# A change to a kernel

A Trainium2 kernel in Tile. Each change is traced through the code before it is run; then its result is given, and at the end why.

## The inputs

From the reference program:

~~~python
D_MODEL = 1024
BATCH = 1
SEQ = 512
DEPTH = 1
GRID_W = 64
CTX_LEN = 256
BLK = 128
WINDOW = 128
ROPE_BASE = 10000.0
EPS = 1e-6
NEG = -1e30
A_HEADS = 8
A_KV = 2
A_DH = 64
B_GROUPS = 4
B_DG = 64
B_CHUNK = 128
C_HEADS = 4
C_DQ = 32
C_DV = 64
D_MIX = A_HEADS * A_DH + B_GROUPS * B_DG + C_HEADS * C_DV
OFF_AQ = 0
OFF_AK = OFF_AQ + A_HEADS * A_DH
OFF_AV = OFF_AK + A_KV * A_DH
OFF_BU = OFF_AV + A_KV * A_DH
OFF_BV = OFF_BU + B_GROUPS * B_DG
OFF_CQ = OFF_BV + B_GROUPS * B_DG
OFF_CK = OFF_CQ + C_HEADS * 2 * C_DQ
OFF_CV = OFF_CK + C_HEADS * 2 * C_DQ
D_IN = OFF_CV + C_HEADS * C_DV
MOE_GROUPS = 4
MOE_PER_GROUP = 4
N_EXPERTS = MOE_GROUPS * MOE_PER_GROUP
MOE_TOPK = 2
D_EXPERT = 512
DEPTH_2 = 2
N_MEM = 256
HEAD_DIM = 64
SWA_HEADS = 8
SWA_KV_HEADS = 2
SWA_GROUP = SWA_HEADS // SWA_KV_HEADS
SB_HEADS = 8
SB_BLOCK = 128
HGRN_HEAD_DIM = 128
HGRN_HEADS = D_MODEL // HGRN_HEAD_DIM
HGRN_CHUNK = 32
XA_HEADS = 4
XA_HEAD_DIM = D_MODEL // XA_HEADS
CONV_WIDTH = 3
def setup_inputs(seed=0):
    out = dict(first_inputs(seed))
    for name, value in second_inputs(seed + 1).items():
        if name != "x":
            out[name + "_2"] = value
    return out
def setup_inputs(seed=0):
    import zlib
    import numpy as np
    out = dict(_drawn_inputs(seed))
    spreads = {}
    factors = {'b_ada': 3.379,
     'g_mix': 8.0,
     'sink': 8.0,
     'bs_tok': 8.0,
     'g_tok': 8.0,
     'lam_q1': 64.0,
     'lam_k1': 6.348,
     'lam_q2': 8.0,
     'lam_k2': 8.0,
     'g_sub': 8.0,
     'g_ffn': 8.0,
     'b_rg': 8.0,
     'b_re': 8.0,
     'g_final': 3.455,
     'norm_cross_2': 8.0,
     'norm_mem_2': 8.0,
     'swa_q_norm_2': 8.0,
     'swa_k_norm_2': 8.0,
     'swa_sinks_2': 33.208,
     'hgrn_o_norm_2': 19.678,
     'xa_q_norm_2': 8.0,
     'xa_k_norm_2': 8.0,
     'norm_ffn_2': 4.41,
     'ffn_conv_b_2': 4.557}
    for name, (base, spread) in spreads.items():
        noise = np.random.default_rng([zlib.crc32(name.encode()), seed]).standard_normal(out[name].shape)
        drawn = base * np.exp(spread * noise) if base else spread * noise
        out[name] = __import__('jax').numpy.asarray(drawn.astype(out[name].dtype))
    for name, factor in factors.items():
        out[name] = (out[name] * factor).astype(out[name].dtype)
    return out
~~~

## The kernel

This version passes the check below. Parts that the changes do not touch are left out, as marked.

~~~python
import itertools
import math
from contextlib import ExitStack, contextmanager
import numpy as np
import concourse.bass as bass
import concourse.tile as tile
from concourse import mybir
F32 = mybir.dt.float32
F32R = mybir.dt.float32r
BF = mybir.dt.bfloat16
I32 = mybir.dt.int32
AF = mybir.ActivationFunctionType
OP = mybir.AluOpType
AX = mybir.AxisListType
PSUM = bass.MemoryType.PSUM
DRAM = bass.MemoryType.DRAM
D = 1024
S = 512
EPS = 1e-6
NEG = -1e30
CAP = 128
NOVER = 7
# ... lines 23 to 32 stand in the diff
        while done < n:
            if self.cur is None:
                self.cur = [*self.piece(), 0]
            hi, lo, at = self.cur
            m = min(4 - at, n - done)
            yield done, m, hi[:, at:at + m], lo[:, at:at + m]
            done += m
            self.cur = None if at + m == 4 else [hi, lo, at + m]
class K:
    def __init__(self, tc, a, es):
        self.tc, self.nc, self.a = tc, tc.nc, a
        p = lambda n, b, **kw: es.enter_context(tc.tile_pool(name=n, bufs=b, **kw))
        self.cst, self.pc, self.sm = p("cst", 1), None, None
        self.stg = p("stg", 3)
        self.whl = p("whl", 3)
        self.t8 = p("t8", 13)
        self.t2 = p("t2", 8)
        self.ps = p("ps", 4, space=PSUM)
        self.pm = p("pm", 4, space=PSUM)
        self.dr = p("dr", 1, space=DRAM)
        self.aside, self.aside_in_lin = None, 0
        self.ordered, self.tail = False, None
        self.kv, self.kvd, self.memr = {}, {}, None
        self.lo_engine = self.nc.vector
        self.consts()
    SETS = {"Ln": "natural_log_exp_and_others", "Exp": "natural_log_exp_and_others", "Silu": "silu_and_others",
            "Sigmoid": "sigmoid_and_others", "Sin": "trig_and_small", "Gelu_apprx_tanh": "gelu_apprx_tanh_and_others"}
    def act(self, out, in_, func, **kw):
        tc, nc = self.tc, self.nc
        name = str(func).split(".")[-1]
        want = self.SETS.get(name)
        if want is None:
            return nc.scalar.activation(out, in_, func, **kw)
        nosync = lambda i, prev: tc.add_manual_dep(
            i, prev.name, mybir.DependencyInfo(mybir.DependencyClass.NoSync, mybir.DependencyReason.DATA),
            reason="table set")
        if want != self.set_now:
            ld = nc.scalar.preload_act_table_set(want)
            for i in self.set_users:
                nosync(ld.ins, i)
            self.set_now, self.set_load, self.set_users = want, ld.ins, []
        r = nc.scalar.activation(out, in_, func, **kw)
        nosync(r.ins, self.set_load)
        self.set_users.append(r.ins)
        return r
    def after(self, i, prev):
        self.tc.add_manual_dep(i.ins, prev.ins.name, mybir.DependencyInfo(mybir.DependencyClass.NoSync, mybir.DependencyReason.DATA),
                               reason="order")
    def mm(self, *args, **kw):
        return self.queued(self.nc.tensor.matmul(*args, **kw))
    def tr(self, *args):
        return self.queued(self.nc.tensor.transpose(*args))
    def queued(self, i):
        if self.ordered:
            if self.tail is not None:
                self.after(i, self.tail)
            self.tail = i
        else:
            self.tail = None
        return i
    @contextmanager
    def in_order(self, on=True):
        was, self.ordered = self.ordered, on
        yield
# ... lines 97 to 109 left out
    def pack(self, name, queue=None):
        n = sum(w for _, w in PACKS[name])
        t = self.pc.tile([128, n], F32, name="c_" + name, tag="pack")
        (queue or self.nc.scalar).dma_start(t, self.a[name])
        at = {}
# ... lines 115 to 117 left out
    def consts(self):
# ... lines 119 to 121 left out
        self.ones = self.cst.tile([128, 128], F32, name="ones")
        nc.gpsimd.memset(self.ones, 1.0)
# ... lines 124 to 127 left out
        for l in range(2):
            c = self.colt[:, COLMAP[f"xa_kn{l}"]:COLMAP[f"xa_kn{l}"] + 2]
            nc.vector.tensor_scalar(c, c, 1 / 16, None, op0=OP.mult)
    def col(self, name, i=0):
        at = COLMAP[name] + i
        return self.colt[:, at:at + 1]
    def bank(self, dt=F32, shape=(128, 512)):
        return self.ps.tile(list(shape), dt, name="bk", tag="bk")
    def ms(self, dt=F32, shape=(128, 512)):
        return self.pm.tile(list(shape), dt, name="ms", tag="ms")
    def big(self, shape, dt=F32, name="b8"):
        return self.t8.tile([128] + list(shape), dt, name=name, tag="b8")
    def two(self, shape=(512,), dt=F32, name="b2"):
        return self.t2.tile([128] + list(shape), dt, name=name, tag="b2")
    def step(self):
        if self.aside is not None:
            aside, self.aside = self.aside, None
            self.aside = aside if next(aside, "end") != "end" else None
# ... lines 146 to 148 left out
    def load_piece(self, ap):
        nc = self.nc
        for _ in range(self.aside_in_lin):
            self.step()
        st = self.stg.tile([128, 4, 512], F32, name="stage", tag="st")
        nc.sync.dma_start(st, ap)
        hi = self.whl.tile([128, 4, 512], F32R, name="whi", tag="whi")
        lo = self.whl.tile([128, 4, 512], F32R, name="wlo", tag="wlo")
        nc.scalar.activation(hi, st, AF.Copy)
        self.lo_engine.tensor_tensor(lo, st, hi, op=OP.subtract)
        return hi, lo
# ... lines 160 to 162 left out
    def lin(self, *args, **kw):
        for _ in self.lin_steps(*args, **kw):
            pass
    def lin_steps(self, st, ngroups, kt, lhs, evac, weights_move=False, blocks=4, n=512, extra=None, first_k=True, late=()):
        nc = self.nc
        for g in range(ngroups):
            ps = [self.bank() for _ in range(blocks)]
            for k0, cnt, whi, wlo in st.chunks(kt):
# ... lines 171 to 197 left out
    def rstd(self, ps, scale, n=512, out=None):
        nc = self.nc
        m = self.two(name="ms_")[:, :n]
        nc.vector.tensor_scalar(m, ps, scale, EPS, op0=OP.mult, op1=OP.add)
        return self.root(m, n, out)
    def root(self, m, n=512, out=None):
        nc = self.nc
        r = self.two(name="rstd")[:, :n] if out is None else out
# ... lines 206 to 208 left out
        nc.scalar.activation(q, r, AF.Square)
# ... lines 210 to 212 left out
    def norm_r(self, xs, n=512):
        nc = self.nc
        acc = self.two(name="sqa")[:, :n]
        for k in range(8):
            if k == 0:
                nc.scalar.activation(acc, xs(k), AF.Square)
            else:
                sq = self.two(name="sq")[:, :n]
                nc.scalar.activation(sq, xs(k), AF.Square)
                if k < 7:
                    nc.vector.tensor_tensor(acc, acc, sq, op=OP.add)
        ps = self.ms()[:, :n]
        self.mm(ps, self.ones, acc, start=True, stop=False)
        self.mm(ps, self.ones, sq, start=False, stop=True)
        return self.rstd(ps, 1.0 / D, n)
    def norm_parts(self, xs, gain, n, shift, r):
        nc = self.nc
        per = 2048 // n
        his, los = ([self.big([per, n], F32R, name=f"h{w}") for _ in range(8 // per)] for w in ("hi", "lo"))
        def make(ks):
            for k in ks:
# ... lines 234 to 239 left out
    def norm_late(self, gain, tokens=False, again=None):
        nc = self.nc
        his = [self.big([4, 512], F32R, name="hhi") for _ in range(2)]
        los = [self.big([4, 512], F32R, name="hlo") for _ in range(2)]
        n = 1 if again is None else 2
        acc = [self.two(name="sqa") for _ in range(n)]
        for k in range(8):
# ... lines 247 to 249 left out
            sq = self.two(name="sq") if k or n > 1 else acc[0]
            nc.scalar.activation(sq, x, AF.Square)
            for i in range(n):
                if i:
                    nc.vector.scalar_tensor_tensor(acc[i], sq, again[:, k:k + 1], acc[i] if k else sq, op0=OP.mult,
                                                   op1=OP.add if k else OP.bypass)
                elif k:
                    (nc.gpsimd if n > 1 else nc.vector).tensor_tensor(acc[0], acc[0], sq, op=OP.add)
                elif n > 1:
                    nc.gpsimd.tensor_copy(acc[0], sq)
        rs, ts = [], []
        both = self.big([2, 512], F32, name="rnorms") if n > 1 else None
        for i in range(n):
            t = self.ms()
            self.mm(t, self.ones, acc[i], start=True, stop=True)
# ... lines 265 to 270 left out
            self.rstd(t, 1.0 / D, out=r)
            if i:
                nc.vector.tensor_tensor(r, r, rs[0], op=OP.mult)
            rs.append(r)
            if tokens:
                p = self.ms()[:, :4]
                for b in range(4):
                    self.mm(p[:, b:b + 1], acc[i][:, b * 128:(b + 1) * 128], self.ones[:, 0:1], start=True, stop=True)
# ... lines 279 to 288 left out
                ts.append(v)
# ... lines 290 to 297 left out
        nc.vector.scalar_tensor_tensor(q, v, -0.5, q, op0=OP.mult, op1=OP.mult)
        nc.vector.scalar_tensor_tensor(v, q, 1.5, r, op0=OP.add, op1=OP.mult)
    def ada_start(self):
        nc = self.nc
        self.mod = self.pc.tile([128, 2, 48], F32, name="mod")
        c2 = self.colt[:, COLMAP["c2"]:COLMAP["c2"] + 16].rearrange("p (k c) -> p k c", c=2)
        self.sc = self.pc.tile([128, 8, 32], F32, name="sc")
        nc.gpsimd.memset(self.sc, 0.0)
        self.act(self.sc[:, :, 0:2], c2, AF.Silu)
    def ada(self, rounds):
        nc = self.nc
        for r in rounds:
            ps = self.ms()
            for k in range(8):
                st = self.stg.tile([128, 4, 512], F32, name="stage", tag="st")
                nc.sync.dma_start(st, self.a["w_ada"][r * 8 + k])
                for j in range(4):
                    self.mm(ps[32 * j:32 * j + 32], self.sc[:, k], st[:, j], start=k == 0, stop=k == 7)
                if k < 7:
                    yield
            row = self.two(name="modr")
            nc.vector.tensor_copy(row, ps)
            t = self.ms()
            for b in range(4):
                self.tr(t[:, b * 128:(b + 1) * 128], row[:, b * 128:(b + 1) * 128], self.ident)
            tv = t.rearrange("p (b j r) -> p j b r", b=4, j=4)
            bias = self.colt[:, COLMAP["b_ada"] + r * 16:COLMAP["b_ada"] + r * 16 + 16]
            for c in range(2 if r == 0 else 1):
                nc.vector.tensor_tensor(self.mod[:, c, r * 16:(r + 1) * 16].rearrange("p (j b) -> p j b", j=4),
                                        tv[:, :, :, c], bias.rearrange("p (j b) -> p j b", j=4), op=OP.add)
            yield
    def gains(self, name, c, chunk):
        g = self.pc.tile([128, 8], F32, name=f"gain_{name}{c}")
        at = COLMAP[name]
        self.nc.vector.scalar_tensor_tensor(g, self.mod[:, c, chunk * 8:chunk * 8 + 8], 1.0, self.colt[:, at:at + 8],
                                            op0=OP.add, op1=OP.mult)
        return g
    def rope(self, out, ps, nh, r, n, cos, sin):
        nc = self.nc
        w = 2 * r * n
        t = self.two(name="rt")[:, :nh * w]
        nc.vector.tensor_tensor(out.rearrange("p (h d) -> p h d", h=nh), ps.rearrange("p (h d) -> p h d", h=nh),
                                cos[:, None, :].to_broadcast([128, nh, w]), op=OP.mult)
        tv = t.rearrange("p (h r s d) -> p h r s d", h=nh, r=r, s=2)
        pv = ps.rearrange("p (h r s d) -> p h r s d", h=nh, r=r, s=2)
        sv = sin.rearrange("p (r s d) -> p r s d", r=r, s=2)
        for e in range(2):
            nc.vector.tensor_tensor(tv[:, :, :, e], pv[:, :, :, 1 - e],
                                    sv[:, None, :, e].to_broadcast([128, nh, r, n]), op=OP.mult)
        nc.gpsimd.tensor_tensor(out, out, t, op=OP.add)
    def flip(self, src, nb, dst, scale=1.0):
        t = self.ms()
        for i in range(nb):
            self.tr(t[:, i * 128:(i + 1) * 128], src[:, i * 128:(i + 1) * 128], self.ident)
        self.nc.scalar.activation(dst, t[:, :nb * 128].rearrange("p (i t) -> p i t", i=nb), AF.Copy, scale=scale)
    def spill_x(self):
        self.xd = self.dr.tile([128, 8, 512], F32, name="xd")
        for i in range(2):
            self.nc.scalar.dma_start(self.xd[:, 4 * i:4 * i + 4], self.xs[i])
    def load_x(self, src=None):
        src = self.xd if src is None else src
        xs = [self.big([4, 512], F32, name=f"x{i}") for i in range(2)]
        for i in range(2):
# ... lines 361 to 367 stand in the diff
        maskA = k1("maskA")
        wsT = k1("wsT").rearrange("p (g q) -> p g q", g=4)
        rows = self.rows
        row = lambda n: rows[:, ROWMAP[n][0]:ROWMAP[n][0] + ROWMAP[n][1]]
        bd64 = k1("bd64")
        identr = self.pc.tile([128, 128], F32R, name="identr")
        nc.vector.tensor_copy(identr, self.ident)
# ... lines 375 to 383 stand in the diff
            nc.vector.scalar_tensor_tensor(sc_, row(f"lam_q{i + 1}"), 1.0, row(f"lam_k{i + 1}"), op0=OP.mult, op1=OP.mult,
                                           accum_out=lam[:, i:i + 1])
        self.act(lam[:, 0:2], lam[:, 0:2], AF.Exp)
        lam_init = 0.8 - 0.6 * math.exp(0.0)
        nc.vector.scalar_tensor_tensor(lam[:, 2:3], lam[:, 0:1], lam_init, lam[:, 1:2], op0=OP.add, op1=OP.subtract)
        gs = self.colt[:, COLMAP["g_sub"]:COLMAP["g_sub"] + 1]
        nc.vector.tensor_scalar(gs, gs, 1.0 - lam_init, None, op0=OP.mult)
        t = [self.big([2048], F32, name=n) for n in ("kva", "cvo")]
        ka, va = t[0][:, :768], t[0][:, 768:1536].rearrange("p (b d) -> p b d", b=6)
        cv = t[1][:, :1536].rearrange("p (b d) -> p b d", b=6)
# ... lines 394 to 400 stand in the diff
            if g > 1:
                return
            w = 256 if g else 512
            if k0 == 0:
                for b in range(2):
                    cps[b] = self.ms()
            for b in range(2):
                for j in range(cnt):
                    chi, clo = hc(k0 + j)
                    c = slice(b * 128, (b + 1) * 128)
                    k = k0 + j
                    self.mm(cps[b][:, :w], chi[:, c], whi[:, j, :w], start=k == 0, stop=False)
                    self.mm(cps[b][:, :w], chi[:, c], wlo[:, j, :w], start=False, stop=False)
                    self.mm(cps[b][:, :w], clo[:, c], whi[:, j, :w], start=False, stop=k == 7)
            if k0 + cnt == 8:
                for b in range(2):
                    evac_c(g, b, cps[b])
        def stack(src, dst, keys):
            for i in range(2):
                w = self.two(dt=F32R, name="cst")
                v = w.rearrange("p (m c s d) -> p m c s d" if keys else "p (m s c d) -> p m c s d", m=4, s=2, c=2)
                s = src[:, i * 128:(i + 1) * 128].rearrange("p (m d) -> p m d", m=4)[:, :, None, :].to_broadcast([128, 4, 2, 32])
                nc.scalar.activation(v[:, :, :, 0], s, AF.Copy)
                nc.vector.tensor_tensor(v[:, :, :, 1], s, v[:, :, :, 0], op=OP.subtract)
                t = self.ms(F32R)
                for m in range(4):
                    self.tr(t[:, m * 128:(m + 1) * 128], w[:, m * 128:(m + 1) * 128], identr)
                (nc.vector.tensor_copy if i else nc.scalar.copy)(dst(i), t.rearrange("p (m t) -> p m t", m=4))
        keys_at = lambda b: lambda i: ck[b // 2][:, 4 * i:4 * i + 4, (b % 2) * 128:(b % 2) * 128 + 128]
        def evac_c(g, b, ps):
            t = self.two(name="kc")
            if g == 0:
                nc.vector.tensor_copy(t[:, :128], ps[:, :128])
                flip(t, 1, ka[:, None, b * 128:(b + 1) * 128])
                nc.scalar.activation(va[:, b], ps[:, 128:256], AF.Copy)
                nc.scalar.activation(cv[:, b], ps[:, 256:512], AF.Copy)
            else:
                nc.vector.tensor_copy(t[:, :256], ps[:, :256])
                stack(t[:, :256], keys_at(b), True)
        def evac(g, b, ps):
            tok = slice(b * 128, (b + 1) * 128)
            if g == 0:
                t = self.two(name="kr")[:, :128]
                self.rope(t, ps[:, :128], 2, 2, 16, cosA[:, b], sinA[:, b])
                flip(t, 1, ka[:, None, 256 + b * 128:256 + (b + 1) * 128])
                nc.scalar.activation(va[:, 2 + b], ps[:, 128:256], AF.Copy)
                nc.scalar.activation(cv[:, 2 + b], ps[:, 256:512], AF.Copy)
            elif g == 1:
                t = self.two(name="cr")
                self.rope(t, ps, 16, 2, 8, cosC[:, b], sinC[:, b])
                stack(t[:, :256], keys_at(2 + b), True)
                stack(t[:, 256:], lambda i: cq[i][:, :, tok], False)
            elif g == 2:
                t = self.two(name="qr")
                self.rope(t, ps, 8, 2, 16, cosA[:, b], sinA[:, b])
                flip(t, 4, self.qa[:, :, tok], scale=0.125)
            else:
                self.act(self.uv[:, :, b], ps.rearrange("p (s d) -> p s d", s=2), AF.Gelu_apprx_tanh)
        self.aside, self.aside_in_lin = self.ada((1,)), 2
        lin = self.lin_steps(st, 4, 8, hx, evac, weights_move=True, extra=extra, late=(3,))
        for i, _ in enumerate(itertools.islice(lin, 18)):
            if i == 10:
                st.ahead = 1
# ... lines 464 to 467 left out
        def map_(n, h):
            p = ps_[n, h] = self.whl.tile([128, 2, 768], F32, name="cp", tag="wlo" if h % 2 else "whi")
            b = [self.ms() for _ in range(3)]
# ... lines 471 to 561 left out
        def gated():
# ... lines 563 to 570 left out
            for i in range(2):
                sq = self.two(name="vsq").rearrange("p (a d) -> p a d", a=8)
                nc.scalar.activation(sq, vg[:, 8 * i:8 * i + 8], AF.Square)
                nc.vector.tensor_reduce(var[:, 8 * i:8 * i + 8], sq, axis=AX.X, op=OP.add)
# ... lines 575 to 579 left out
            for gp in range(2):
                t = self.ms()
                for i in range(2):
# ... lines 583 to 585 left out
                    nc.vector.scalar_tensor_tensor(u[:, :, d], t[:, i * 256:(i + 1) * 256].rearrange("p (n d) -> p n d", n=4),
                                                   self.col("bs_tok", g), u[:, :, d], op0=OP.add, op1=OP.mult)
# ... lines 588 to 594 left out
        def maps_out():
            for f in range(2):
                sq = self.two(name="osq")
                nc.scalar.activation(sq, oc[f], AF.Square)
                t = self.ms()
                self.mm(t, bd64, sq, start=True, stop=True)
                r = self.rstd(t, 1 / 64)
# ... lines 602 to 618 left out
        for _ in range(4):
            self.step()
        map_(*todo[0])
        for i, (n, h) in enumerate(todo):
# ... lines 623 to 627 left out
            if i in (13,):
                next(win)
# ... lines 630 to 643 left out
        self.aside = self.ada((2,))
        for i, _ in enumerate(win):
            if i == 1:
                maps_out()
            next(side, None)
            self.step()
        for _ in side:
            pass
# ... lines 652 to 660 left out
        self.lin(Stream(self, self.a["w_out"]), 2, 8, yparts, add_gated)
# ... lines 662 to 674 left out
    def moe(self):
# ... lines 676 to 701 left out
        def steps(n):
            for _ in itertools.islice(aside, n):
                pass
# ... lines 705 to 708 left out
        hf = [self.big([4, 512], F32, name="h2f") for _ in range(2)]
# ... lines 710 to 770 left out
        self.mm(pp, trib, mb, start=True, stop=False)
# ... lines 772 to 808 left out
        slot = self.pc.tile([128, 2, 4], I32, name="slot")
# ... lines 810 to 865 left out
        def static(e):
            def job():
                if e % 4 == 0 and e:
                    lists(e // 4)
                return Stream(self, self.a["w_moe"][e]), idx[:, e:e + 1], moed[e * CAP:e * CAP + 128, :]
            return job
        def overflow(j, ei, ix):
            er = nc.values_load(ei[0:1, 0:1], engines=[mybir.EngineType.SP], min_val=0, max_val=15)
            w = self.a["w_moe"][bass.ds(er, 1)].rearrange("o n p a c -> (o n) p a c")
            return Stream(self, w), ix[:, 0:1], moed[bass.ds(j * CAP + 16 * CAP, CAP), :]
# ... lines 876 to 886 left out
        for b in range(4):
# ... lines 888 to 893 left out
            ys.append(rr)
# ... lines 895 to 899 left out
    def experts(self, jobs, h2d):
# ... lines 901 to 917 left out
        def prod(st, o, n, hi, lo):
            for k0, cnt, whi, wlo in st.chunks(n):
# ... lines 920 to 932 left out
        def down(e):
            st, _, out = todo[e]
# ... lines 935 to 940 left out
            for c in range(2):
                o = self.bank()
                prod(st, o, 4, lambda k: hh[:, k * 128:(k + 1) * 128], lambda k: hl[:, k * 128:(k + 1) * 128])
# ... lines 944 to 957 left out
    def rope_tables(self, k3):
# ... lines 959 to 986 left out
        for i in range(2):
# ... lines 988 to 994 left out
            tabs.append((tc_, ts_))
        return tabs
    def swa_sb(self):
# ... lines 998 to 1004 left out
        at, fin = COLMAP["norm_mix0"], COLMAP["g_final"]
# ... lines 1006 to 1018 left out
        def heads(ps, nh, b, tab, scale):
            sq = self.two(name="hsq")[:, :nh * 64]
            nc.scalar.activation(sq, ps, AF.Square)
            v = self.sm.tile([128, nh], F32, name=f"hv{nh}")
            nc.vector.tensor_reduce(v, sq.rearrange("p (h d) -> p h d", h=nh), axis=AX.X, op=OP.add)
# ... lines 1024 to 1031 left out
        def evac(g, b, ps):
            tok = slice(b * 128, (b + 1) * 128)
            if g == 0:
                raw = self.two(name="hraw")
                nc.scalar.copy(raw, ps)
                self.flip(heads(raw, 8, b, tabs[0], 0.125), 4, qa[:, :, tok])
# ... lines 1038 to 1041 left out
        st = Stream(self, self.a["w_abin"])
        self.lin(st, 2, 8, parts, evac, weights_move=True)
# ... lines 1044 to 1048 left out
        for k in range(8):
            nc.vector.scalar_tensor_tensor(self.x(k), self.x(k), self.col("g_final", k), r1, op0=OP.mult, op1=OP.mult)
        self.spill_x()
        def values():
            ps = [self.bank() for _ in range(4)]
            for s0, cnt, whi, wlo in st.chunks(4):
# ... lines 1055 to 1067 left out
        self.aside = itertools.chain(values(), self.lin_steps(st, 2, 8, parts, evac_f, first_k=False))
# ... lines 1069 to 1073 left out
        def window(n):
            o = self.ms()
            w = 256 if n else 128
            for g in range(2):
                r64 = slice(g * 64, g * 64 + 64)
                pp = []
                for hp in range(2):
# ... lines 1081 to 1100 left out
                    pp.append(p)
# ... lines 1102 to 1113 left out
        def sticks(hb):
            A, C = [], []
            mm = lambda o, l, r, s, e: self.mm(o, l, r, start=s, stop=e, skip_group_check=True)
            def scores(o, h, kb, first):
                r64 = slice(h * 64, h * 64 + 64)
                return mm(o, kb_[r64, hb, kb * 128:(kb + 1) * 128], qb[r64, hb, kb * 128:], first, False)
            def second(o, h, kb, prev):
                self.after(scores(o, h, kb, False), prev)
            def fails(z, diag, e=None):
# ... lines 1123 to 1126 left out
                self.act(e, e, AF.Ln, bias=self.ones[:, 0:1])
# ... lines 1128 to 1141 left out
            for h in range(2):
                z = self.ms()
                second(z[:, 384:], h, 3, scores(z[:, :384], h, 1, True))
                A.append((z, fails(z, dA)))
# ... lines 1146 to 1148 left out
            for h in range(2):
                z = self.bank()
                scores(z, h, 0, True)
                C.append((z, fails(z, dC)))
            rest = []
# ... lines 1154 to 1181 left out
        self.lin(Stream(self, self.a["w_about"]), 2, 8,
                 lambda k: (ya[0][:, k], ya[1][:, k]) if k < 4 else (yb[0][:, k - 4], yb[1][:, k - 4]), self.add_x)
    def hgrn(self):
# ... lines 1185 to 1204 left out
        for i in range(2):
            t = self.pc.tile([128, 4, 128], F32, name=f"st{i}")
            nc.gpsimd.memset(t, 0.0)
            sts.append(t)
        parts, (rn,), rt = self.norm_late(lambda k: self.col("norm_mix1", k), tokens=True)
        self.spill_x()
        st = Stream(self, self.a["w_hin"])
        y = [self.big([4, 512], F32, name=f"hy{i}") for i in range(2)]
        def project(qt, res):
# ... lines 1214 to 1231 left out
            yield from self.lin_steps(st, 1, 8, parts, evac, first_k=qt == 0, late=(0,))
        def project_vg(v, gt):
            ps = [self.bank() for _ in range(4)]
            for k0, cnt, whi, wlo in st.chunks(8):
# ... lines 1236 to 1262 left out
        def chain(qt, P, kk, q, sf, v, gt):
            banks = [[self.ms() for _ in range(2)] for _ in range(2)]
# ... lines 1265 to 1276 left out
            for l in range(7):
# ... lines 1278 to 1280 left out
                X = [self.two(name=f"hx") for _ in range(2)]
                Pv, Sv, qv, kv = vw(P), vw(sf), vw(q), vw(kk)
                nb = 512 // B
                for h in range(2):
# ... lines 1285 to 1287 left out
                    nc.gpsimd.tensor_tensor(xw[:, :, 0], kv[:, hm, 0], Sv[:, hm, 0], op=OP.mult)
# ... lines 1289 to 1309 left out
            for h in range(2):
# ... lines 1311 to 1352 left out
                sq = self.two(name="hosq")
                nc.scalar.activation(sq, o, AF.Square)
                t = self.ms()
                self.mm(t, self.ones, sq, start=True, stop=True)
                nc.vector.scalar_tensor_tensor(y[hh // 4][:, hh % 4], o, self.col("o_norm"), gt[:, h], op0=OP.mult, op1=OP.mult)
                m = both[:, h]
                nc.vector.tensor_scalar(m, t, 1 / 128, EPS, op0=OP.mult, op1=OP.add)
                means.append(m)
# ... lines 1361 to 1363 left out
                w = y[qt // 2][:, (qt * 2 + h) % 4]
                nc.vector.tensor_tensor(w, w, self.root(means[h]), op=OP.mult)
        res = {}
        for _ in project(0, res):
            pass
        yp = []
        def parts_of(qt):
            for k in (2 * qt, 2 * qt + 1):
                self.split(yp[k // 4][0][:, k % 4], yp[k // 4][1][:, k % 4], y[k // 4][:, k % 4])
        def out_steps():
            for i in range(2):
                yp.append([self.big([4, 512], F32R, name=f"hyp{i}{j}") for j in range(2)])
            for qt in range(3):
                parts_of(qt)
            yield from self.lin_steps(Stream(self, self.a["w_hout"]), 2, 8,
                                      lambda k: (yp[k // 4][0][:, k % 4], yp[k // 4][1][:, k % 4]), self.add_x)
        for qt in range(3):
            self.aside = itertools.chain(project_vg(*res[qt][4:]), project(qt + 1, res))
            means = chain(qt, *res[qt])
            self.finish()
            finish(qt, means)
        self.load_x()
        out = out_steps()
        self.aside = itertools.chain(project_vg(*res[3][4:]), itertools.islice(out, 6))
        finish(3, chain(3, *res[3]))
        self.finish()
        parts_of(3)
        for _ in out:
            pass
    def mem_parts(self, l):
        nc = self.nc
        mt = self.big([8, 256], F32, name="mem")
        nc.sync.dma_start(mt, self.a["memT"])
        hi, lo = self.big([8, 256], F32R, name="mhi"), self.big([8, 256], F32R, name="mlo")
        for k in range(8):
            g = self.col(f"norm_mem{l}", k)
            nc.scalar.activation(hi[:, k], mt[:, k], AF.Copy, scale=g)
            nc.vector.scalar_tensor_tensor(lo[:, k], mt[:, k], g, hi[:, k], op0=OP.mult, op1=OP.subtract)
        return lambda k: (hi[:, k], lo[:, k]), mt
    def mem_factor(self, mt):
        nc = self.nc
        self.memr = self.cst.tile([128, 256], F32, name="memr")
        self.memt = self.cst.tile([128, 2], F32, name="memt")
        acc = self.two(name="sqa")[:, :256]
        for k in range(8):
            sq = self.two(name="sq")[:, :256] if k else acc
            nc.scalar.activation(sq, mt[:, k], AF.Square)
            if k:
                nc.gpsimd.tensor_tensor(acc, acc, sq, op=OP.add)
        ps = self.ms()
        self.mm(ps[:, :256], self.ones, acc, start=True, stop=True)
        for b in range(2):
            self.mm(ps[:, 256 + b:257 + b], acc[:, b * 128:(b + 1) * 128], self.ones[:, 0:1], start=True, stop=True)
        self.rstd(ps[:, :256], 1.0 / D, 256, out=self.memr)
        nc.vector.tensor_scalar(self.memt, ps[:, 256:258], 1.0 / D, EPS, op0=OP.mult, op1=OP.add)
        self.small_rstd(self.memt, 2)
    def mem_kv(self, *args):
        for _ in self.mem_kv_steps(*args):
            pass
    def mem_kv_steps(self, l, parts, half):
        nc = self.nc
        if l not in self.kvd:
            self.kvd[l] = self.dr.tile([2, 128, 2048], F32, name=f"kvd{l}")
# ... lines 1427 to 1445 stand in the diff
        if half == 0:
            out = self.big([8, 256], F32, name=f"kh{l}")
            yield from self.lin_steps(st, 2, 8, parts, ev_k, n=256)
        else:
            out = self.big([2, 1024], F32, name=f"vv{l}")
            yield from self.lin_steps(st, 2, 8, parts, ev_v, weights_move=True, blocks=2)
        nc.scalar.dma_start(self.kvd[l][half], out.rearrange("p a b -> p (a b)"))
    def load_kv(self, l):
        kh = self.big([8, 256], F32, name=f"kh{l}")
        vv = self.big([2, 1024], F32, name=f"vv{l}")
        self.nc.scalar.dma_start(kh.rearrange("p a b -> p (a b)"), self.kvd[l][0])
        self.nc.scalar.dma_start(vv.rearrange("p a b -> p (a b)"), self.kvd[l][1])
        self.kv[l] = (kh, vv)
    def cross(self, l):
        nc = self.nc
        kh, vv = self.kv[l]
        parts, (rn,), _ = self.norm_late(lambda k: self.col(f"norm_cross{l}", k))
        q = [self.big([4, 512], F32, name="xq") for _ in range(2)]
        sqs = {}
        def ev_q(g, m, ps):
            (nc.vector.tensor_copy if m % 2 else nc.scalar.copy)(q[g][:, m], ps)
            sq = sqs[m] = self.two(name="qsq")
            nc.scalar.activation(sq, q[g][:, m], AF.Square)
            if m % 2:
                nc.gpsimd.tensor_tensor(sq, sq, sqs[m - 1], op=OP.add)
                t = self.ms()
                self.mm(t, self.ones, sq, start=True, stop=True)
                v = self.two(name="qv")
                nc.vector.tensor_tensor(v, t, rn, op=OP.mult)
                nc.vector.tensor_tensor(v, v, rn, op=OP.mult)
                r = self.rstd(v, 1.0 / 256)
                nc.vector.tensor_tensor(r, r, rn, op=OP.mult)
                for b in range(2):
                    w = q[g][:, m - 1 + b]
                    nc.vector.scalar_tensor_tensor(w, w, self.col(f"xa_qn{l}", b), r, op0=OP.mult, op1=OP.mult)
        ohi, olo = [], []
        def head(h):
            if h % 2 == 0:
                ohi.append(self.big([4, 512], F32R, name="ohi"))
                olo.append(self.big([4, 512], F32R, name="olo"))
            qh = lambda b: q[h // 2][:, (h % 2) * 2 + b]
            m = self.sm.tile([128, 4], F32, name="xm")
            p = [self.two(name="xp").rearrange("p (n k) -> p n k", n=2) for _ in range(2)]
            den = self.sm.tile([128, 4], F32, name="xden")
            for n2 in range(2):
                s = self.ms()
                for n in (2 * n2, 2 * n2 + 1):
                    for b in range(2):
                        self.mm(s[:, (n % 2) * 256:(n % 2 + 1) * 256], qh(b)[:, n * 128:(n + 1) * 128],
                                         kh[:, h * 2 + b], start=b == 0, stop=b == 1)
                nc.vector.tensor_reduce(m[:, 2 * n2:2 * n2 + 2], s.rearrange("p (n k) -> p n k", n=2), axis=AX.X,
                                        op=OP.max, negate=True)
                for n in (2 * n2, 2 * n2 + 1):
                    self.act(p[n2][:, n % 2], s[:, (n % 2) * 256:(n % 2 + 1) * 256], AF.Exp, bias=m[:, n:n + 1],
                             accum_out=den[:, n:n + 1])
            yield
            nc.vector.reciprocal(den, den)
            for n in range(4):
                pn = p[n // 2][:, n % 2]
                nc.vector.tensor_scalar(pn, pn, den[:, n:n + 1], None, op0=OP.mult)
            pt = []
            for b in range(2):
                t = self.ms()
# ... lines 1509 to 1512 left out
                pt.append(w)
# ... lines 1514 to 1522 left out
        def heads(h):
            for _ in itertools.zip_longest(head(h), head(h + 1)):
                self.step()
        qs = self.lin_steps(Stream(self, self.a[f"w_xq{l}"]), 2, 8, parts, ev_q)
        for _ in itertools.islice(qs, 9):
            pass
        self.aside = qs
        heads(0)
        self.finish()
        out = self.lin_steps(Stream(self, self.a[f"w_xo{l}"]), 2, 8,
                             lambda k: (ohi[k // 4][:, k % 4], olo[k // 4][:, k % 4]), self.add_x)
        self.aside = itertools.islice(out, 4)
        heads(2)
        self.finish()
        for _ in out:
            pass
    def add_x(self, g, m, ps):
        x = self.x(g * 4 + m)
        self.nc.vector.tensor_tensor(x, x, ps, op=OP.add)
    def ffn(self, l):
        nc = self.nc
        parts, (rn,), _ = self.norm_late(lambda k: self.col(f"norm_ffn{l}", k))
        up = Stream(self, self.a[f"w_up{l}"])
        down = Stream(self, self.a[f"w_dn{l}"])
        for g0, g1 in ((0, 6), (6, 11)):
            act = {}
            us = {}
            def ev(g, m, ps, g0=g0):
                G = g0 + g
                f = G * 2 + (m % 2) + (22 if m >= 2 else 0)
                u, w = self.two(name="u"), self.sm.tile([128, 512], F32, name="uw")
                nc.vector.tensor_tensor(w, ps, rn, op=OP.mult)
                nc.scalar.activation(u, w, AF.Identity, bias=self.col(f"conv_b{l}", f),
                                     scale=self.col(f"conv_w2{l}", f))
                nc.vector.scalar_tensor_tensor(u[:, 1:], w[:, :511], self.col(f"conv_w1{l}", f), u[:, 1:],
                                               op0=OP.mult, op1=OP.add)
                nc.vector.scalar_tensor_tensor(u[:, 2:], w[:, :510], self.col(f"conv_w0{l}", f), u[:, 2:],
                                               op0=OP.mult, op1=OP.add)
                if m < 2:
                    self.act(u, u, AF.Silu)
                    us[m] = u
                else:
                    if m == 2:
                        act[G] = self.big([2, 2, 512], F32R, name="act")
                    nc.gpsimd.tensor_tensor(u, u, us[m - 2], op=OP.mult)
                    self.split(act[G][:, m - 2, 0], act[G][:, m - 2, 1], u)
            self.lin(up, g1 - g0, 8, parts, ev, first_k=g0 == 0)
            self.lin(down, 2, 2 * (g1 - g0),
                     lambda k, g0=g0: (act[g0 + k // 2][:, k % 2, 0], act[g0 + k // 2][:, k % 2, 1]), self.add_x)
def build(tc, a):
    with ExitStack() as es:
        k = K(tc, a, es)
        with k.phase("mix"):
            mem, mt = k.mem_parts(0)
            k.ada_start()
            ada = k.ada((0,))
            kv = k.mem_kv_steps(0, mem, 0)
            for i in range(4):
                next(kv)
                for _ in range(2):
                    next(ada, None)
                if i == 1:
                    k.load_x(a["xT"])
                elif i == 2:
# ... lines 1587 to 1605 stand in the diff
            k.swa_sb()
        with k.phase("cross"):
            k.load_kv(0)
            k.cross(0)
        with k.phase("ffn0"):
            k.ffn(0)
        with k.phase("hgrn"):
            k.hgrn()
        with k.phase("cross1"):
            k.load_kv(1)
            k.cross(1)
        with k.phase("ffn1"):
            k.ffn(1)
        for i in range(2):
            tc.nc.sync.dma_start(a["out"][:, 4 * i:4 * i + 4], k.xs[i])
COLMAP = {}
def _colbuild():
    at = 0
    for name, n in COLS:
        COLMAP[name] = at
        at += n
    return at
COLS = [("c2", 16), ("b_ada", 48), ("g_mix", 8), ("g_ffn", 8), ("g_sub", 1), ("bs_tok", 4), ("g_final", 8), ("o_norm", 1)]
PACKS = {"k1": [("cosA", 256), ("sinA", 256), ("cosC", 128), ("sinC", 128), ("maskA", 384), ("wsT", 512), ("bd64", 128)],
         "k2": [("w_r", 160), ("triS", 128), ("iota", 128), ("misc", 172)],
         "k3": [("inv", 32), ("swa", 128), ("maskS", 256), ("triS", 128), ("ntri", 128), ("none", 128)],
         "k4": [("maskH", 192), ("lb", 16)]}
MISC = {"prio": 0, "tok": 4, "base": 12, "kval": 76}
ROWMAP, NROW = {}, 0
for _n, _w in (("lam_q1", 32), ("lam_k1", 32), ("lam_q2", 32), ("lam_k2", 32), ("sink", 8), ("g_tok", 256), ("b_r", 20)):
    ROWMAP[_n] = (NROW, _w)
    NROW += _w
for _l in range(2):
    COLS += [(f"norm_mix{_l}", 8), (f"norm_mem{_l}", 8), (f"xa_kn{_l}", 2), (f"norm_cross{_l}", 8), (f"xa_qn{_l}", 2), (f"norm_ffn{_l}", 8),
             (f"conv_b{_l}", 44), (f"conv_w0{_l}", 44), (f"conv_w1{_l}", 44), (f"conv_w2{_l}", 44)]
NCOL = _colbuild()
def slices(w, groups):
    K_ = w.shape[0]
    out = []
    for cols in groups:
        s = w[:, cols].reshape(K_ // 128, 128, 512)
        out.append(s)
    s = np.concatenate(out)
    pad = -len(s) % 4
    assert not pad
    return np.ascontiguousarray(s.reshape(-1, 4, 128, 512).transpose(0, 2, 1, 3))
def cols512(n):
    return [np.arange(i, i + 512) for i in range(0, n, 512)]
def fl(x):
    return np.ascontiguousarray(x.T.reshape(-1, 128, x.shape[0]).transpose(1, 0, 2))
def host(i):
    o, parts_ = {}, {}
    g = lambda n: np.asarray(i[n])
    o["ident"] = np.eye(128, dtype=np.float32)
    o["xT"], o["ctxT"] = fl(g("x")[0]), fl(g("ctx")[0])
    o["w_ada"] = np.ascontiguousarray(g("w_ada")[0].reshape(8, 128, 3, 4, 512).transpose(2, 0, 1, 3, 4)).reshape(24, 128, 4, 512)
    ar = np.arange
    qperm = np.concatenate([ar(64) + 64 * (gg * 4 + j) for j in range(4) for gg in range(2)])
    o["w_in"] = slices(g("w_in")[0], [np.concatenate([ar(512, 768), ar(1792, 2048)]),
                                      np.concatenate([ar(1536, 1792), ar(1280, 1536)]), qperm, ar(768, 1280)])
    o["w_out"] = slices(g("w_out")[0][np.concatenate([ar(768, 1024), ar(512, 768), qperm])], cols512(1024))
    t = ar(S)
    for nm, n in (("A", 16), ("C", 8)):
        inv = np.float32(10000.0) ** (-ar(n, dtype=np.float32) / np.float32(n))
# ... lines 1670 to 1679 left out
    parts_["bd64"] = np.kron(np.eye(2), np.ones((64, 64))).astype(np.float32)
# ... lines 1681 to 1697 left out
    for l in range(2):
        cols[f"norm_mem{l}"] = g("norm_mem_2")[l]
        cols[f"xa_kn{l}"] = g("xa_k_norm_2")[l]
# ... lines 1701 to 1706 left out
        kv = g("xa_w_kv_2")[l]
        o[f"w_xkv{l}"] = slices(kv, cols512(2048))
# ... lines 1709 to 1715 left out
        for k0, k1 in ((0, 12), (12, 22)):
            for c in range(2):
                s.append(dn[k0 * 128:k1 * 128, c * 512:(c + 1) * 512].reshape(k1 - k0, 128, 512))
# ... lines 1719 to 1756 left out
    for k_, its in PACKS.items():
# ... lines 1758 to 1760 left out
def kernel(**inputs):
# ... lines 1762 to 1773 left out
    got = r.results[0]["out_0"]
    return np.ascontiguousarray(got.transpose(2, 1, 0).reshape(1, S, D))
~~~

## The check

Each version is built for the chip and then run in the instruction-level simulator with its race detector on. The run must end, and the outputs must be finite and agree with the reference within bounds. A version can fail by a data race, a semaphore race, a deadlock, NaN or inf, wrong values, a read of memory that it has not written, or a refusal by the build. The simulator fills memory that was never written with NaN and refuses most reads of bytes that still belong to an earlier tile. Tile gives a tile its slot at its first write; tiles of one tag take their slots in the order in which the code first writes them, while other ready work may be reordered; a deadlock over slots is found when the kernel is built. The race detector takes semaphore waits and drains, with what follows from them, as order. Queue order serves between TensorE's matmuls and transposes, except in the row-tile case below; on another engine it does not order a compute instruction's write after an earlier compute instruction's read, whatever the distance. It also counts as data races, when nothing orders them, two engines on one PSUM bank and 32-partition quadrant, reads included; two matmuls from different row tiles of one tiling mode into one bank and quadrant; and two Pool instructions in which different Q7 cores both read or both write the same 16 partitions, the cores being counted from each operand's start partition. A wait on an engine's compute instruction covers its earlier compute instructions. Most reads of SBUF or PSUM bytes last written under another tensor's name are refused, padding included.

## Change 1, to the kernel above

~~~diff
--- before.py
+++ after.py
@@ -23,10 +23,12 @@
 class Stream:
     def __init__(self, k, ap, ahead=0):
         self.k, self.ap, self.i, self.ahead, self.cur, self.got = k, ap, 0, ahead, None, []
+    def fetch(self):
+        self.got.append(self.k.load_piece(self.ap[self.i]))
+        self.i += 1
     def piece(self):
         while len(self.got) <= self.ahead and self.i < self.ap.shape[0]:
-            self.got.append(self.k.load_piece(self.ap[self.i]))
-            self.i += 1
+            self.fetch()
         return self.got.pop(0)
     def chunks(self, n):
         done = 0
@@ -361,7 +363,7 @@
             self.nc.sync.dma_start(xs[i], src[:, 4 * i:4 * i + 4])
         self.xs = xs
         self.x = lambda j: xs[j // 4][:, j % 4]
-    def first(self):
+    def first(self, rest):
         nc = self.nc
         k1 = self.pack("k1", nc.sync)
         cosA, sinA, cosC, sinC = (k1(n).rearrange("p (b d) -> p b d", b=4) for n in ("cosA", "sinA", "cosC", "sinC"))
@@ -375,9 +377,14 @@
         gx, gc = self.gains("g_mix", 0, 1), self.gains("g_mix", 1, 1)
         hx, make_x = self.norm_parts(self.x, lambda k: gx[:, k:k + 1], 512, lambda k: self.mod[:, 0, k:k + 1], self.rx)
         hc, make_c = self.norm_parts(self.ct, lambda k: gc[:, k:k + 1], 256, lambda k: self.mod[:, 1, k:k + 1], self.rc)
-        for ks in (range(4), range(4, 8)):
-            make_x(ks)
-            make_c(ks)
+        st = Stream(self, self.a["w_in"])
+        st.fetch()
+        make_x(range(4))
+        make_c(range(4))
+        for _ in rest:
+            pass
+        make_x(range(4, 8))
+        make_c(range(4, 8))
         lam = self.pc.tile([128, 4], F32, name="lam")
         sc_ = self.two(name="lamt")[:, :32]
         for i in range(2):
@@ -394,7 +401,6 @@
         oc = [v[:, 1536:] for v in t]
         ck = [self.big([8, 256], F32R, name="ckT") for _ in range(3)]
         cq = [self.big([4, 512], F32R, name="cqT") for _ in range(2)]
-        st = Stream(self, self.a["w_in"])
         cps = {}
         flip = self.flip
         def extra(g, k0, cnt, whi, wlo):
@@ -1427,19 +1433,20 @@
         raw, sqs = {}, {}
         out = None
         def ev_k(g, m, ps):
-            raw[m] = w = self.two(name="kraw")[:, :256]
-            nc.vector.tensor_tensor(w, ps[:, :256], self.memr, op=OP.mult)
-            sq = self.two(name="ksq")[:, :256]
-            nc.scalar.activation(sq, w, AF.Square)
-            sqs[m] = sq
-            if m % 2:
-                q = self.ms()[:, :256]
-                self.mm(q, self.ones, sqs[m - 1], start=True, stop=False)
-                self.mm(q, self.ones, sq, start=False, stop=True)
-                r = self.rstd(q, 1.0 / 256, 256)
-                for b in range(2):
-                    nc.vector.scalar_tensor_tensor(out[:, g * 4 + m - 1 + b], raw[m - 1 + b],
-                                                   self.col(f"xa_kn{l}", b), r, op0=OP.mult, op1=OP.mult)
+            if m % 2 == 0:
+                raw[m], sqs[m] = self.two(name="kraw"), self.two(name="ksq")
+                raw[m + 1], sqs[m + 1] = raw[m][:, 256:], sqs[m][:, 256:]
+                raw[m], sqs[m] = raw[m][:, :256], sqs[m][:, :256]
+            nc.vector.tensor_tensor(raw[m], ps[:, :256], self.memr, op=OP.mult)
+            nc.scalar.activation(sqs[m], raw[m], AF.Square)
+            if m == 3:
+                q = self.ms()
+                for i in range(4):
+                    self.mm(q[:, (i // 2) * 256:(i // 2 + 1) * 256], self.ones, sqs[i], start=i % 2 == 0, stop=i % 2 == 1)
+                r = self.rstd(q, 1.0 / 256)
+                for i in range(4):
+                    nc.vector.scalar_tensor_tensor(out[:, g * 4 + i], raw[i], self.col(f"xa_kn{l}", i % 2),
+                                                   r[:, (i // 2) * 256:(i // 2 + 1) * 256], op0=OP.mult, op1=OP.mult)
         def ev_v(g, m, ps):
             nc.scalar.activation(out[:, m, g * 512:(g + 1) * 512], ps, AF.Copy, scale=self.memt[:, m:m + 1])
         st = Stream(self, self.a[f"w_xkv{l}"][4 * half:4 * half + 4])
@@ -1587,19 +1594,20 @@
                     ct = k.big([8, 256], F32, name="ctx")
                     tc.nc.sync.dma_start(ct, a["ctxT"])
                     k.ct = lambda j: ct[:, j]
+                if i == 3:
+                    next(ada, None)
+                    break
+                for _ in range(3 + i % 2):
+                    next(kv, None)
                 if i == 0:
                     k.mem_factor(mt)
-                for _ in range(3 + i % 2):
-                    next(kv, None)
                 if i == 1:
                     k.rx = k.norm_r(k.x)
                 elif i == 2:
                     k.rc = k.norm_r(k.ct, 256)
-            for _ in kv:
-                pass
             k.rows = k.const("rows", queue=tc.nc.sync)
             with k.phase("first"):
-                k.first()
+                k.first(kv)
             with k.phase("moe"):
                 k.moe()
         with k.phase("swa"):
~~~

### Trace

1. The hunks.
   - `Stream.fetch` splits one load out of `piece`.
   - `first(self, rest)` takes a generator.
   - `first` builds the `w_in` stream early, calls `st.fetch()` (tags st, whi, wlo), makes k 0-3, drains `rest`, then makes k 4-7. The later `st = Stream(...)` goes.
   - `ev_k` uses one 512-wide kraw/ksq per two blocks, one `ms` bank and one `rstd` per group.
   - `build` moves `mem_factor` behind the three extra `next(kv)` of i = 0, breaks at i = 3 after an extra `next(ada, None)`, and hands `kv` to `first`.

2. `mem_factor` moved: does an `ev_k` read `self.memr` while it is None?
   - The yields of `lin_steps` are in lines left out, but printed callers fix them. `itertools.islice(out, 6)` in `hgrn` runs when only `parts_of(0..2)` exist, that is k 0-5. `islice(out, 4)` in `cross` is set up with only ohi[0], that is k 0-3. Both fit one yield per k, eight or more per group.
   - At i = 0 there are 1 + 3 = 4 calls: k = 0..3. No evacuation is reached.
   - `mem_factor(mt)` then sets memr and memt.
   - i = 1 makes 5 calls, 9 in all. Group 0 is evacuated here and memr is set. The attribute is looked up when `ev_k` runs, so the right tile is used.

3. Exhaustion. After i = 2 there are 13 calls, and `next(kv)` at i = 3 is the 14th of about 16, so there is no StopIteration. The rest (the end of group 1, its evacuation, the `kvd` store) runs inside `first`. The `ada((0,))` generator yields 7 + 1 = 8 times and gets 2 × 4 = 8 calls. The eighth writes `self.mod`. The extra call only ends it. `gains` in `first` therefore reads a written mod.

4. `ev_k` by hand.
   - m = 0: tiles kraw and ksq [128, 512]. `raw[m + 1] = raw[m][:, 256:]` is taken before `raw[m]` is cut to `[:, :256]`, so the order is right. m = 1 fills the upper halves.
   - m = 2 makes the next pair.
   - m = 3 also runs the sums: i = 0, 1 into q columns 0-255, i = 2, 3 into 256-511. All 512 columns are written before `rstd` reads them with n = 512.
   - Output: `out[:, g * 4 + i]`, gain `i % 2`, r half `i // 2`. The old form used m-1+b with gain b and the pair's r, so the indices agree.
   - Operands: the second operand of each VectorE operation comes from SBUF except `ps` in the first multiply and q in `rstd`, so at most one is in PSUM.

5. Two accumulation groups in one bank: does the second `start` spoil the first sum? The Trainium skill's PSUM page says that `first_mm` clears has_written bits over the bank, not data. The first group is closed at i = 1 before i = 2 starts, and nothing accumulates into 0-255 afterwards. The four matmuls are issued in that order, and the page says matmuls start and complete in program order. The reader on VectorE takes its dependency on the bank tile q. All four use full 128 rows, hence no different row tiles.

6. Tag b2, 8 slots, group 1's evacuation. rx and rc are live, as their readers `make_x(4..8)` and `make_c(4..8)` come later. kraw × 2 and ksq × 2 make 6. `rstd` takes a 7th (ms_) and an 8th (rstd). A third temporary q is in hidden lines; a ninth tile would need a release. Each ksq is last read by the matmuls that precede the write of ms_, so these slots come free without any later instruction. No cycle. The make lines 234-239 are left out; any temporaries of the first half are written before kraw of group 1 and finish on their own inputs.

7. Tag b8, 13 slots, at the drain of `rest`: mem, mhi, mlo, kh, x0, x1, ctx = 7, even counting mem. `make_x(range(4))` first writes one hi and one lo (per = 4), and `make_c(range(4))` one each (per = 8): 11 in all. After `rest` the mhi, mlo and kh readers are all issued, and `make_x(4..8)` adds two, giving 13 at most even before any release. The kva, cvo, ck and cq tiles follow as before, with the memory tiles releasable.

8. The early fetch. The kv stream has 4 pieces. The fourth is loaded at k = 12 of 16, the 14th call, so `rest` loads nothing. With `w_in` piece 0 loaded, whi and wlo hold kv piece 3 and `w_in` piece 0: 2 of 3 slots. Stage slots are released by the split. The loads wait on DMA, on earlier splits and on earlier kv and ada matmuls. The first `piece()` finds `len(got)` = 1 > ahead 0 and pops it; `ap[0]` is not loaded twice, as `fetch` advanced `i`.

9. Lost steps: piece 0 now loads while `aside_in_lin` is 0, so `ada((1,))` starts two steps later. Can `self.aside = self.ada((2,))` cut it off? In the 18 calls, pieces 1-3 load at k = 4, 8, 12, and at call 17, with ahead = 1, pieces 4 and 5: at least 4 × 2 = 8 steps. ada((1,)) needs 8 for its final write. `self.finish()` follows as well. It completes.

10. `ms` banks with that shift, 4 slots. In groups 0 and 1, cps holds 2 and ada's ps 1, leaving one for flip or stack. Each transient t is transposed, then copied out by ACT or VectorE, then free; nothing it waits for lies behind the ada matmuls. ada's own t comes after `tensor_copy(row, ps)`, at piece 4, when the cps banks are issued to their last reader. Progress holds.

11. Tag bk: `rest` keeps four banks, and `first` calls `bank` only after the drain. The make lines are hidden, yet before the drain of `rest` nothing in the printed code of `first` takes a bank.

12. Pools: `rest` runs within phase "first", but the printed `ev_k`, the kvd store and the banks use t2, pm, ps, t8, cst and dr, all opened in `__init__`. A swap of `self.pc` does not touch them. `out` was bound before the phase. The kvd store and the later `load_kv` are ordered by Tile on the DRAM tile.

13. Weighing. No fault was found. The riskiest new access is `ev_k` reading `self.memr`, closed by the 4 calls at i = 0 ending at k = 3 with `k.mem_factor(mt)` next. The second risk is the b2 pressure of step 6, relieved by the ksq releases. A residual doubt lies in hidden `lin_steps` and make lines. The forecast is that this version should pass.

Verdict before the run: it passes the check (chance of passing: 88 in 100).

### Result

The version passed the check.

## Why change 1 passed

A near version deadlocked:

~~~text
DeadlockException: Deadlock detected!
Tile rq_643 (needed by I-644, InstActivation from kernel.py::211) is waiting for a slot of tag 'b2' of pool 't2' (bufs=8); all of that tag's slots are held by kraw_500, kraw_597, kraw_613, kraw_629, ms__638, rstd_369, rstd_475, rstd_640.
Tile bk_925 (needed by I-947, InstMatmult from kernel.py::84) is waiting for a slot of tag 'bk' (without tag= or offset=, a tile's tag is its name) of pool 'ps' (bufs=4); all of that tag's slots are held by bk_698, bk_699, bk_700, bk_701.
[cut]
~~~

From that version to this one:

~~~diff
--- before.py
+++ after.py
@@ -1434,9 +1434,10 @@
         out = None
         def ev_k(g, m, ps):
-            raw[m] = w = self.two(name="kraw")[:, :256]
-            nc.vector.tensor_tensor(w, ps[:, :256], self.memr, op=OP.mult)
-            sq = self.two(name="ksq")[:, :256]
-            nc.scalar.activation(sq, w, AF.Square)
-            sqs[m] = sq
+            if m % 2 == 0:
+                raw[m], sqs[m] = self.two(name="kraw"), self.two(name="ksq")
+                raw[m + 1], sqs[m + 1] = raw[m][:, 256:], sqs[m][:, 256:]
+                raw[m], sqs[m] = raw[m][:, :256], sqs[m][:, :256]
+            nc.vector.tensor_tensor(raw[m], ps[:, :256], self.memr, op=OP.mult)
+            nc.scalar.activation(sqs[m], raw[m], AF.Square)
             if m == 3:
                 q = self.ms()
~~~

Tag `b2` has 8 slots, and group 1's evacuation is the tight place. In the near version `ev_k` took one `kraw` per block but waited for `m == 3`, so four were held. Its message lists four `kraw`, `ms__638`, `rstd_640`, and `rstd_369` and `rstd_475`, most likely `k.rx` and `k.rc`, which `make_x(range(4, 8))` and `make_c(range(4, 8))` still read. That is 4 + 2 + 2 = 8, and `rq_643`, the root's temporary, is the ninth. The `kraw` tiles are last read by the final `scalar_tensor_tensor`, which needs `r`; `r` needs `rq`. That closes the cycle. The four held `bk` tiles are likely its consequence.

`raw[m + 1], sqs[m + 1] = raw[m][:, 256:], sqs[m][:, 256:]` packs two blocks in a tile. The count becomes 2 + 2 + 2 = 6, and `rq` is the seventh; the `ksq` slots come free after the sums.

The kernel before the change also took a separate `kraw` for each of a group's four blocks, but ran `rstd` at each odd `m`, so only two `kraw` stood open.

The rule of a slot at first write is stated under The check; the pool size is in the code, and the message names the holders.

On a chip. No chip run of this version is shown, and a pass in the simulator leaves that open.

The trace in hindsight. The forecast was right. Step 6 decided it: two `kraw`, two factors, and `ksq` last read before `ms_` is written. It left the temporary open ("A third temporary q is in hidden lines"); the message shows it as `rq`, and the pass settles that it fits.

Step 9 is false in "at call 17, with ahead = 1, pieces 4 and 5": `st.ahead = 1` is set after the eleventh yield, so piece 4 already loads with piece 3 at k = 12, and piece 5 does not load in the 18 calls. The total is 4 × 2 = 8 steps, just the 8 that ada((1,)) needs.

Step 10 is false in "when the cps banks are issued to their last reader": at k = 12 group 1's cps still accumulates. Two cps, ada's `ps` and `t` make four, which fits.

Steps 2, 3, 8 and 9 rested on left-out yields of `lin_steps`, step 11 on hidden make lines. The message speaks against step 3 where it places all of group 1's evacuation inside `first`: `kraw_500` is numbered 97 before `kraw_597`, while the later ones are 16 apart, so the first block was most likely evacuated by the `next(kv)` of i = 3. Step 6's "written before kraw of group 1" falls with it for the make temporaries, without harm, since they finish on their own inputs.

To carry over. When an evacuation is batched to serve more blocks per call, count per tag every tile held until the batched step, together with that step's own temporaries and long-lived tiles of the tag whose readers come later, against `bufs`.
